# A change to a kernel

A Trainium2 kernel in raw Bass. Each change is traced through the code before it is run; then its result is given, and at the end why.

## The inputs

From the reference program:

~~~python
D_MODEL = 1024
BATCH = 1
SEQ = 256
DEPTH = 2
N_HEADS = 16
HEAD_DIM = D_MODEL // N_HEADS
ROPE_THETA = 10000.0
NORM_EPS = 1e-6
PLE_DIM = 256
N_MIXERS = 2
N_MOBA_LAYERS = (DEPTH + 1) // 2
N_NSA_LAYERS = DEPTH // 2
NEG_INF = -1e30
FORCE_SCORE = 1e30
MOBA_BLOCK = 256
MOBA_TOPK = 3
MOBA_Q_CHUNK = 16
MOBA_IN = 4 * D_MODEL
NSA_KV_GROUPS = 4
NSA_HEADS_PER_GROUP = N_HEADS // NSA_KV_GROUPS
NSA_KV_DIM = NSA_KV_GROUPS * HEAD_DIM
NSA_N_BRANCH = 3
CMP_LEN = 32
CMP_STRIDE = 16
CMP_HIDDEN = 4 * HEAD_DIM
SEL_BLOCK = 64
SEL_TOPN = 16
WINDOW = 512
NSA_Q_CHUNK = 64
NSA_IN = D_MODEL + 2 * NSA_N_BRANCH * NSA_KV_DIM + NSA_N_BRANCH * N_HEADS + D_MODEL
DEPTH_2 = 1
CHUNK = 64
MIX_WIDTH = D_MODEL
LRU_WIDTH = MIX_WIDTH // 2
LRU_BLOCKS = 8
LRU_BLOCK = LRU_WIDTH // LRU_BLOCKS
CONV_WIDTH = 4
LRU_C = 8.0
ATT_WIDTH = MIX_WIDTH - LRU_WIDTH
ATT_HEADS = 8
ATT_HEAD_DIM = ATT_WIDTH // ATT_HEADS
LEFT_CHUNKS = 8
BAND_CHUNKS = LEFT_CHUNKS + 1
REL_CLIP = 128
MEM_LEN = 256
def setup_inputs(seed=0):
    out = dict(first_inputs(seed))
    for name, value in second_inputs(seed + 1).items():
        if name != "x":
            out[name + "_2"] = value
    return out
def setup_inputs(seed=0):
    import zlib
    import numpy as np
    out = dict(_drawn_inputs(seed))
    spreads = {}
    factors = {'norm_gain': 6.655,
     'moba_q_gain': 8.0,
     'moba_k_gain': 8.0,
     'nsa_q_gain': 8.0,
     'nsa_k_gain': 8.0,
     'ple_gate_gain': 64.0,
     'gate_a_b_2': 64.0,
     'gate_x_b_2': 64.0,
     'norm_grp_a_2': 30.632,
     'norm_grp_b_2': 32.336,
     'norm_cross_2': 8.0,
     'norm_mem_2': 8.0,
     'norm_ffn_2': 28.376,
     'norm_final_2': 7.966,
     'norm_mix_2': 8.0,
     'conv_b_2': 8.0,
     'expert_u_2': 2.77}
    for name, (base, spread) in spreads.items():
        noise = np.random.default_rng([zlib.crc32(name.encode()), seed]).standard_normal(out[name].shape)
        drawn = base * np.exp(spread * noise) if base else spread * noise
        out[name] = __import__('jax').numpy.asarray(drawn.astype(out[name].dtype))
    for name, factor in factors.items():
        out[name] = (out[name] * factor).astype(out[name].dtype)
    return out
~~~

## The kernel

This version passes the check below. Parts that the changes do not touch are left out, as marked.

~~~python
import numpy as np
import concourse.bass as bass
from concourse import mybir
from contextlib import ExitStack
FP32 = mybir.dt.float32
F32R = mybir.dt.float32r
U32 = mybir.dt.uint32
ALU = mybir.AluOpType
ACT = mybir.ActivationFunctionType
AX = mybir.AxisListType
P = 128
T = 256
TT = T // P
D = 1024
KT = D // P
CW = 512
HEADS, HD = 16, 64
# ... lines 18 to 23 left out
NCMP, CMP_LEN, CMP_STRIDE = 15, 32, 16
# ... lines 25 to 32 left out
SCALE = HD ** -0.5
# ... lines 34 to 47 left out
def taken_before(c, who):
    return 2 * sum(1 for s in TAKER[:max(c, 0)] if s == who)
# ... lines 50 to 63 left out
FRT, NFRT = columns(bias=8 * 256, wp=2 * 2048, w2=256, glw=8 * 48, bd=2 * 4 * 128)
def build(nc, x_d, mem_d, keep_d, tab_d, sml_d, frt_d, final_d, w_d, sk_d, ex_d, out_d):
    ctx = ExitStack()
    with ctx:
# ... lines 68 to 79 left out
        sc8 = sb("sc8", [P, 200])
        gact = sb("gact", [P, 2, T])
        ghi = sb("ghi", [P, 2, T], F32R)
        glo = sb("glo", [P, 2, T], F32R)
        x = xw[:, :].rearrange("p (t n) -> p t n", t=TT)
        idxT = xw[:, 0:3 * T].rearrange("p (s t) -> p s t", s=3)
        onehot = raw[:, :, :].rearrange("p a (b s j n) -> p (a b) s j n", b=2, s=2, j=4)
        slots = [raw[:, 0, :], raw[:, 1, :], arena[:, 0:UNIT], arena[:, UNIT:2 * UNIT]]
        xslots = [raw[:, 0, :], raw[:, 1, :], xw[:, :]]
        base = 2 * UNIT
        R = arena[:, base:base + 8192]
        rows = R.rearrange("p (t n) -> p t n", t=TT)
        QT = arena[:, base + 8192:base + 10240].rearrange("p (b t) -> p b t", t=T)
        KTb = arena[:, base + 10240:base + 12288].rearrange("p (b t) -> p b t", t=T)
        OR = arena[:, base + 12288:base + 14336].rearrange("p (t n) -> p t n", t=TT)
        S = arena[:, base + 14336:base + 16384]
        at_tab = base + 16384
        tab = arena[:, at_tab:at_tab + NTAB]
# ... lines 98 to 106 stand in the diff
            return tb(name, SML, sml)
        def fr(name):
            return frt[:, FRT[name][0]:FRT[name][1]]
        ident = tb("ident", KEEP, keep)
        half_of = tb("half")
        cosT = tb("cos").rearrange("p (t d) -> p t d", t=TT)
        sinT = tb("sin").rearrange("p (t d) -> p t d", t=TT)
        cmp_mask = tb("cmp_mask").rearrange("p (t g n) -> p t g n", t=TT, g=GROUPS)
        pT = sm("pT").rearrange("p (l k t) -> p l k t", l=2, k=2)
        wp = fr("wp").rearrange("p (l k n) -> p l k n", l=2, k=2)
        w2 = fr("w2").rearrange("p (v k n) -> p v k n", v=2, k=2)
        glw = fr("glw").rearrange("p (k n) -> p k n", k=KT)
        bd = fr("bd").rearrange("p (g b n) -> p g b n", g=2, b=4)
        bias = fr("bias").rearrange("p (h n) -> p h n", h=8)
        ss, var, root, rinv, tmp = (sc8[:, 16 * i:16 * i + 16] for i in range(5))
        mx = sc8[:, 80:84]
        sums = sc8[:, 84:96]
        rsum = sc8[:, 192:196]
# ... lines 125 to 131 left out
        sq = [S[:, 1024 * i:1024 * i + 1024].rearrange("p (t n) -> p t n", t=TT) for i in range(2)]
        bank = [ctx.enter_context(nc.psum_tensor(f"bank{i}", [P, 512], FP32)) for i in range(8)]
# ... lines 134 to 140 left out
        piece_lo = [sem(f"piece_lo{u}") for u in range(4)]
# ... lines 142 to 147 left out
        proj_done, takenA, takenV = sem("proj_done"), sem("takenA"), sem("takenV")
# ... lines 149 to 151 left out
        s_done, m_ready, p_ready, pt_done, pt_ready, o_done, o_taken = (
            sem(n) for n in ("s_done", "m_ready", "p_ready", "pt_done", "pt_ready", "o_done", "o_taken"))
# ... lines 154 to 176 left out
        def keys(parity, b, odd, nk):
            return (odd[b] if parity else KTb[:, b, :])[:, 0:nk]
        def group(jobs, out, gates=None):
            return dict(jobs=jobs, out=out, gates=gates)
        def groups_moba():
            for h0 in range(0, HEADS, 4):
                for t in range(TT):
                    nk = P * (t + 1)
                    jobs = []
                    for h in range(h0, h0 + 4):
                        b = h // 2
                        jobs.append(dict(q=[QT[:, b, P * t:P * t + P]], k=[keys(h % 2, b, odd_moba, nk)], nk=nk,
                                         mask=tb("causal")[:, 256 - nk:256], scale=SCALE,
                                         v=[rows[:, kb, 2048 + HD * h:2048 + HD * h + HD] for kb in range(t + 1)]))
                    yield group(jobs, OR[:, t, HD * h0:HD * h0 + 4 * HD].rearrange("p (j d) -> p j d", j=4))
        def groups_nsa():
            for g in range(GROUPS):
                a = g // 2
                for r in range(4):
                    h = 4 * g + r
                    for t in range(TT):
                        q = [QT[:, 4 * a + r, P * t:P * t + P]]
                        nk = P * (t + 1)
                        jobs = [dict(q=q, k=[keys(g % 2, 4, odd_nsa, P)], nk=P, mask=cmp_mask[:, t, g, :], scale=SCALE,
                                     v=[KTb[:, 5, 64:128]])]
                        for br, col in ((1, 1792), (2, 2304)):
                            jobs.append(dict(q=q, k=[keys(g % 2, 2 * (br - 1) + a, odd_nsa, nk)], nk=nk,
                                             mask=tb("causal")[:, 256 - nk:256], scale=SCALE,
                                             v=[rows[:, kb, col + HD * g:col + HD * g + HD] for kb in range(t + 1)]))
                        yield group(jobs, OR[:, t, HD * h:HD * h + HD], gl[:, t, 3 * h:3 * h + 3])
        vmix = arena[:, base + 11264:base + 12288].rearrange("p (t n) -> p t n", t=TT)
        def groups_chunk():
            for h0 in range(0, 8, 4):
                for t in range(TT):
                    nk = P * (t + 1)
                    jobs = []
                    for h in range(h0, h0 + 4):
                        b = h // 2
                        jobs.append(dict(q=[QT[:, b, P * t:P * t + P]], k=[keys(h % 2, b, odd_mix, nk)], nk=nk,
                                         mask=bias[:, h, 256 - nk:256], scale=SCALE,
                                         v=[vmix[:, kb, HD * h:HD * h + HD] for kb in range(t + 1)]))
                    yield group(jobs, OR[:, t, 512 + HD * h0:512 + HD * h0 + 4 * HD].rearrange("p (j d) -> p j d", j=4))
        vmem = R[:, 0:2048].rearrange("p (t n) -> p t n", t=TT)
        def groups_mem():
            for h0 in range(0, MEM_HEADS, 2):
                for t in range(TT):
                    jobs = [dict(q=[QT[:, 2 * h + k, P * t:P * t + P] for k in range(2)],
                                 k=[KTb[:, 2 * h + k, :] for k in range(2)], nk=T, mask=tb("zeros"),
                                 scale=MEM_HD ** -0.5,
                                 v=[vmem[:, kb, MEM_HD * h:MEM_HD * h + MEM_HD] for kb in range(2)])
                            for h in range(h0, h0 + 2)]
                    yield group(jobs, OR[:, t, MEM_HD * h0:MEM_HD * h0 + 2 * MEM_HD].rearrange("p (j d) -> p j d", j=2))
        PHASES, FIRST_JOB, n_groups, n_jobs = [], [], 0, 0
        for groups in (groups_moba, groups_nsa, groups_chunk, groups_mem):
            FIRST_JOB.append(n_jobs)
            PHASES.append([])
            for g in groups():
                for slot, j in enumerate(g["jobs"]):
# ... lines 235 to 240 stand in the diff
        def destinations(c):
            s, i = RUN[c], c - first_of(RUN[c])
            if s == "nsa_z":
                return [rows[:, t, 2560 + CW * i:2560 + CW * i + CW] for t in range(TT)]
            if s in ("moba_in", "nsa_in"):
                at = [0, 512, 1024, 1536, 2048, 2560, 3072, 3584][i]
                if s == "nsa_in" and i == 0:
                    return [twice[:, t, :].rearrange("p (g b d) -> p g b d", b=2, d=HD) for t in range(TT)]
                if s == "nsa_in" and i < 3:
                    at = [1024, 0, 512][i]
                return [rows[:, t, at:at + CW] for t in range(TT)]
            if s == "mix_in":
                if i == 4:
                    return [vmix[:, t, :] for t in range(TT)]
                if i == 0:
                    return [xpad[:, 2 * j:2 * j + 2, 3:259] for j in range(2)]
                dst = {1: gg, 2: QT, 3: KTb}[i]
# ... lines 258 to 287 left out
        sel = OR.rearrange("p t n -> p (t n)").rearrange("p (j k) -> p j k", k=16)
        V16 = tab[:, 0:512].rearrange("p (t b n) -> p t b n", t=TT, b=16)
        I16u = tab[:, 512:1024].bitcast(U32).rearrange("p (t b n) -> p t b n", t=TT, b=16)
        TS = S[:, 768:896].rearrange("p (h n) -> p h n", h=PH)
        POS = S[:, 896:1024].bitcast(U32).rearrange("p (h n) -> p h n", h=PH)
        K1u = S[:, 1024:1152].bitcast(U32)
        K2u = S[:, 1152:1280].bitcast(U32)
        K1 = S[:, 1280:1408]
        K2 = S[:, 1408:1536]
        POSf = S[:, 640:768]
        SEL = S[:, 1536:1920].rearrange("p (s n) -> p s n", s=3)
        E = S[:, 1920:2048].rearrange("p (h n) -> p h n", h=PH)
        FT = [b.rearrange("p t n -> p (t n)").rearrange("p (a m) -> p a m", a=16) for b in (OR, KTb)]
# ... lines 301 to 304 left out
        def tr_rows(src, out, gain):
            for t in range(TT):
                for h in range(2):
                    yield dict(blocks=[src[:, t, P * (4 * h + b):P * (4 * h + b) + P] for b in range(4)],
                               at=(slice(None), slice(4 * h, 4 * h + 4), slice(P * t, P * t + P)),
                               out=out[:, 4 * h:4 * h + 4, P * t:P * t + P],
                               gain=None if gain is None else sm(gain)[:, 4 * h:4 * h + 4], rows=t + 1)
# ... lines 312 to 328 left out
        def tr_y():
            for t in range(TT):
                yield dict(blocks=[la[:, b, P * t:P * t + P] for b in range(4)],
                           out=OR[:, t, 0:512].rearrange("p (b n) -> p b n", b=4), gain=None, rows=1)
# ... lines 333 to 338 left out
        SPLIT = dict(norm0="moba_in", mix="mix_in", grp="mix_out", mem="mem_k", cross="mem_q", mem_o="mem_o", ffn="query")
        TR = [("norm0", list(tr_rows(x, hT, "norm0")), 2),
              ("moba_q", list(tr_rows(rows, QT, None)), 2),
              ("moba_k", list(tr_moba_k()), 2),
              ("nsa_q", list(tr_nsa_q()), 1),
              ("nsa_k", list(tr_nsa_k()), 1),
              ("cmp_k", list(tr_cmp_k()), 1),
              ("mix", list(tr_rows(OR, hT, "mix")), 2),
              ("y", list(tr_y()), 1),
              ("grp", list(tr_rows(OR, hT, "grp")), 2),
              ("mem", list(tr_rows(OR, hT, "mem")), 2),
              ("cross", list(tr_rows(OR, hT, "cross")), 2),
              ("mem_o", list(tr_rows(OR, hT, None)), 2),
              ("ffn", list(tr_rows(OR, hT, "ffn")), 2),
              ("sel0", list(tr_sel(0)), 1),
              ("sel1", list(tr_sel(1)), 1)]
        NAMES = [n for n, _, _ in TR]
# ... lines 356 to 362 stand in the diff
            return 4 * PIECES.index(name)
        def nth(name):
            return PIECES.index(name) + 1
        FEEDS = dict(moba_o="moba_out", ple0="ple0", norm1="nsa_in", nsa_o="nsa_out", ple1="ple1")
        def units_before(name):
            return 2 * first_of(FEEDS[name])
        def pieces_of_silu(phase):
            return 4 * phase
        def piece_ends(phase, u):
            return len(PHASES[phase]) * (u + 1) // 4 - 1
        def tr_base(name):
            i = NAMES.index(name)
            return sum(len(g) for _, g, _ in TR[:i]), sum(r for _, _, r in TR[:i])
        def tr_all(name):
            return tr_base(name)[0] + len(TR[NAMES.index(name)][1])
        final = arena[:, 0:D]
        yout = arena[:, D:D + TT * D].rearrange("p (t n) -> p t n", t=TT)
# ... lines 380 to 393 left out
        def _(sp_):
# ... lines 395 to 407 left out
            for u in range(RING, 2 * NCHUNK):
                if u == RING + 4:
                    sp_.dma_start(frt, frt_d).then_inc(frt_loaded, 16)
                if u == 2 * first_of("mem_k"):
                    sp_.wait_ge(tr_done, tr_all("grp"))
                    sp_.wait_ge(y_ready, 1)
                    sp_.dma_start(OR, mem_d).then_inc(mem_loaded, 16)
                if u == 2 * first_of("query"):
                    sp_.wait_ge(o_done, FIRST_JOB[3] + len(PHASES[3]))
                    sp_.dma_start(subk.rearrange("p b n -> p (b n)"), sk_d).then_inc(sk_loaded, 16)
                load(u)
            for i in range(NA):
                if i < 2:
                    sp_.wait_ge(lo_ready, len(SPLIT_UNITS) - 3)
                elif i < 4:
# ... lines 423 to 467 left out
        def _(pe):
            mm = nc.tensor.matmul
            def transposes(name):
                groups, signals = tr_base(name)
                for i, g in enumerate(TR[NAMES.index(name)][1]):
# ... lines 473 to 476 left out
                    for b, src in enumerate(g["blocks"]):
                        last = nc.tensor.transpose(bank[4 + n % 2][:, P * b:P * b + P], src, ident)
                    last.then_inc(tr_done, 1)
            def piece(name, u):
                p = piece_of(name, u)
                for b in range(2):
                    for t in range(TT):
                        k = 2 * u + b
                        last = nc.tensor.transpose(p["bank"][:, T * b + P * t:T * b + P * t + P],
                                                   p["src"][:, t, P * k:P * k + P], ident)
                last.then_inc(piece_done, 1)
            def products(out, hi_pairs, lo_pairs, lo_wait):
                for k, (lhs, rhs) in enumerate(hi_pairs):
                    mm(out, lhs, rhs, start=(k == 0), stop=False)
                lo_wait()
                for k, (lhs, rhs) in enumerate(lo_pairs):
                    last = mm(out, lhs, rhs, start=False, stop=(k == len(lo_pairs) - 1))
                return last
            def unit_of_pieces(c, name, last_piece):
                wh, wl = (w[:, 0, :].rearrange("p (k n) -> p k n", k=KT) for w in (whi, wlo))
                def pair(w, h, ks, first=False, final=False):
                    for j in range(2):
                        for k in ks:
                            last = mm(bank[2 * (c % 2) + j][:, 0:UC], h[:, k, P * j:P * j + P], w[:, k, :],
                                      start=first and k == 0, stop=final and k == KT - 1)
                    return last
                pe.wait_ge(hi_ready, split_before(2 * c) + 1)
                for u in range(4):
                    pe.wait_ge(piece_hi[u], nth(name))
                    pair(wh, hThi, (2 * u, 2 * u + 1), first=True)
# ... lines 507 to 510 left out
                for u in range(4):
                    pe.wait_ge(piece_lo[u], nth(name))
                    last = pair(wh, hTlo, (2 * u, 2 * u + 1), final=True)
                last.then_inc(proj_done, 1)
            def unit_by_tokens(c, half, inner):
# ... lines 516 to 519 left out
                for j in range(2):
                    if j == 1 and inner is not None:
                        inner()
                    for i, (w, h) in enumerate(((wh, hThi), (wl, hThi), (wh, hTlo))):
                        for k in range(KT):
                            last = mm(bank[2 * (c % 2) + half][:, UC * j:UC * j + UC], h[:, k, P * j:P * j + P], w[:, k, :],
                                      start=(i == 0 and k == 0), stop=(i == 2 and k == KT - 1))
                last.then_inc(proj_done, 1)
            def project(c, between=None, pieces=None, inner=None):
                if c >= 2:
                    if taken_before(c - 1, "A"):
                        pe.wait_ge(takenA, taken_before(c - 1, "A"))
                    if taken_before(c - 1, "V"):
                        pe.wait_ge(takenV, taken_before(c - 1, "V"))
                for half in range(2):
                    u = 2 * c + half
                    if half == 1 and between is not None:
                        between()
                    if half == 0 and pieces is not None:
# ... lines 539 to 548 left out
                    for i, j in order:
# ... lines 550 to 552 left out
                        if i == 2 and stage[0] is not None:
# ... lines 554 to 556 left out
                        for k in range(KT):
                            first, final = i == 0 and k == 0, i == 2 and k == KT - 1
                            if c in ACROSS:
                                last = mm(bank[2 * (c % 2) + half][:, T * j:T * j + T], w[:, k, P * j:P * j + P],
                                          h[:, k, :], start=first, stop=final)
                            else:
                                last = mm(bank[2 * (c % 2) + j][:, UC * half:UC * half + UC],
                                          h[:, k, P * j:P * j + P], w[:, k, :], start=first, stop=final)
# ... lines 565 to 572 left out
            def ple(layer, last_piece, following=None):
# ... lines 574 to 578 left out
                for t in range(TT):
                    for k in range(2):
                        last = mm(bank[6 + t][:, :], pT[:, layer, k, P * t:P * t + P], wp[:, layer, k, 0:CW],
                                  start=(k == 0), stop=(k == 1))
                    last.then_inc(ple_done, 1)
                def second_products():
                    for half in range(2):
                        pe.wait_ge(ple_taken, taken + 1 + half)
                        at = slice(CW + UC * half, CW + UC * half + UC)
                        for t in range(TT):
                            for k in range(2):
                                last = mm(bank[6 + half][:, UC * t:UC * t + UC], pT[:, layer, k, P * t:P * t + P],
# ... lines 591 to 593 left out
                        piece(following, 0)
                        piece(following, 1)
                def third_piece():
                    if following:
                        pe.wait_ge(ple_taken, taken + 3)
                        piece(following, 2)
                project(c + 1, second_products, inner=third_piece)
            def added(name, following, last_piece):
                c = first_of(name)
                project(c, pieces=({"moba_out": "moba_o", "nsa_out": "nsa_o"}[name], last_piece))
                def two_pieces():
                    for u in range(2):
                        pe.wait_ge(takenV, taken_before(c + 1, "V"))
                        piece(following, u)
                def third_piece():
                    pe.wait_ge(takenV, taken_before(c + 1, "V") + 1)
                    piece(following, 2)
# ... lines 611 to 645 stand in the diff
                        nb = j["nk"] // P
                        dv = j["v"][0].shape[-1]
                        for b in range(nb):
                            last = mm(bank[2 + j["number"] % 2][:, dv * j["slot"]:dv * (j["slot"] + 1)], PTsb[n % 2][:, b, :], j["v"][b], start=(b == 0),
                                      stop=(b == nb - 1))
                        last.then_inc(o_done, 1)
            pe.wait_ge(tab_loaded, 32)
            transposes("norm0")
            activations("norm0")
            project_all("moba_in")
            pe.wait_ge(roped, 4)
            transposes("moba_q")
            transposes("moba_k")
            pe.wait_ge(tr_taken, tr_all("moba_k"))
            pe.wait_ge(takenA, taken_before(first_of("moba_out"), "A"))
            attention(0, "moba_o")
            def last_gated(phase, name):
                pe.wait_ge(silu_ready, pieces_of_silu(phase) + 4)
                piece(name, 3)
            def last_added(name, following):
                pe.wait_ge(takenV, taken_before(first_of(name) + 2, "V"))
# ... lines 667 to 670 left out
            pe.wait_ge(piece_lo[2], nth("moba_o"))
# ... lines 672 to 674 left out
            for i in range(5):
                project(c + i, pieces=("norm1", lambda: last_ple(0, "norm1")) if i == 0 else None)
                if i == 0:
                    pe.wait_ge(hT_kept, 4)
                    for t in range(TT):
                        for k in range(KT):
                            last = mm(bank[6][:, 48 * t:48 * t + 48], hT[:, k, P * t:P * t + P], glw[:, k, :],
                                      start=(k == 0), stop=(k == KT - 1))
                    last.then_inc(gl_done, 1)
                if i >= 1:
                    pe.wait_ge(takenA, taken_before(c + 1, "A"))
# ... lines 686 to 693 left out
            for v in range(2):
                c = first_of("cmp") + v
                pe.wait_ge(dup_taken, 2 * GROUPS * (v + 1))
                pe.wait_ge(takenA, taken_before(c - 1, "A"))
                for half in range(2):
# ... lines 699 to 701 left out
                    for a in range(8):
                        last = mm(bank[2 * (c % 2)][:, 0:256], FT[v][:, 8 * half + a, :], w[:, a, :],
# ... lines 704 to 715 left out
            for v in range(2):
                pe.wait_ge(hidT_ready, v + 1)
                for b in range(2):
                    last = mm(bank[6 + v][:, 256:256 + HD], hidT[v][:, P * b:P * b + P], w2[:, v, b, :], start=(b == 0), stop=(b == 1))
# ... lines 720 to 735 left out
            for g in range(2):
                if g == 1:
                    pe.wait_ge(u_ready, 1)
                for b in range(4):
                    last = mm(high[b], bd[:, g, b, :], xc[:, b, :], start=True, stop=True)
# ... lines 741 to 744 left out
            pe.wait_ge(takenA, taken_before(first_of("mix_out"), "A"))
# ... lines 746 to 757 left out
            pe.wait_ge(takenA, taken_before(first_of("mem_o"), "A"))
# ... lines 759 to 765 left out
            for q in range(5):
                if q < 4:
                    project(first_of("query") + q)
                if q > 0:
                    pe.wait_ge(takenA, taken_before(first_of("query") + q, "A"))
                    for t in range(TT):
# ... lines 772 to 774 left out
                        for b in range(4 * q - 4, 4 * q):
                            last = mm(bank[6 + n % 2][:, P * (b % 4):P * (b % 4) + P], QP[:, b, P * t:P * t + P],
                                      subk[:, b, :], start=True, stop=True)
                        last.then_inc(sc_done, 1)
            for t in range(TT):
                for h in range(2):
                    last = mm(bank[2 * t + h][:, :], ident, x[:, t, CW * h:CW * h + CW], start=True, stop=False,
# ... lines 782 to 798 left out
            def w_group(r, b, ge, at):
# ... lines 800 to 804 left out
                for j in range(4):
                    last = mm(wbank[b][:, P * j:P * j + P], onehot[:, r, 0, j, :], onehot[:, r, 1, j, :],
# ... lines 807 to 814 left out
            def out_part(j, t, final):
                b, half = v_at(j)
                for h in range(2):
                    at = slice(half.start + CW * h, half.start + CW * h + CW)
                    tok = slice(P * t, P * t + P)
                    for i, (g, w) in enumerate(((ghi, whi), (ghi, wlo), (glo, whi))):
                        last = mm(bank[2 * t + h][:, :], g[:, j % 2, tok], w[:, b, at], start=False,
# ... lines 822 to 851 left out
        def _(pool):
            G = nc.gpsimd
            before = {2 * first_of(chunk) + (2 if first_of(chunk) else 1): stage for stage, chunk in SPLIT.items()}
            for s, u in enumerate(SPLIT_UNITS):
                if u in before:
                    n0 = parts_before(before[u])
                    for i, g in enumerate(TR[NAMES.index(before[u])][1][:2]):
                        pool.wait_ge(hThi_ready, n0 + i + 1)
# ... lines 860 to 879 left out
        def _(act):
# ... lines 881 to 890 left out
            def squares(src, width, parts=1, scratch=S):
                for t in range(TT):
                    for q in range(parts):
                        last = A(scratch[:, 0:width], src[:, t, width * q:width * q + width], ACT.Square,
# ... lines 895 to 910 left out
            def take(c, func=ACT.Copy, scale=1.0, split_first=True):
                if c not in ACROSS and split_first:
                    split_on(c)
                for j, dst in enumerate(destinations(c)):
# ... lines 915 to 917 left out
                    src = bank[2 * (c % 2) + j][:, :]
                    if c in ROPED:
# ... lines 920 to 922 left out
                        A(sq[n % 2][:, j, 0:ROPE_COLS[n]], src[:, 0:ROPE_COLS[n]], ACT.Square,
                          scale=scale[:, j:j + 1]).then_inc(sq_ready, 1)
                    if c == first_of("nsa_in"):
                        src = src.rearrange("p (g d) -> p g d", d=HD).unsqueeze(2).to_broadcast([P, 8, 2, HD])
                    if c in ACROSS:
                        src = src.rearrange("p (b t) -> p b t", b=2)
                    if c == first_of("mix_in") + 3:
                        A(dst, src, func, scale=half_of[:, 0:1])
                        A(QT[:, 4 + 2 * j:6 + 2 * j, :], src, func, scale=half_of[:, 1:2]).then_inc(takenA, 1)
                    else:
                        A(dst, src, func, scale=scale if isinstance(scale, float) else scale[:, j:j + 1]).then_inc(takenA, 1)
            def piece_hi_act(name, u):
                p = piece_of(name, u)
                act.wait_ge(piece_done, pieces_before(name) + u + 1)
                act.wait_ge(proj_done, units_before(name))
# ... lines 938 to 940 left out
            def take_ple(layer, following):
                c = first_of(f"ple{layer}")
                take(c, ACT.Tanh, x_scale2)
                for half in range(2):
# ... lines 945 to 948 left out
                    last.then_inc(takenA, 1)
# ... lines 950 to 955 left out
            def split_added(name, following):
                split_on(first_of(name))
                split()
                piece_hi_act(following, 0)
                piece_hi_act(following, 2)
                split()
            def take_all(name, func=ACT.Copy, scale=1.0):
                for c in range(first_of(name), first_of(name) + RUN.count(name)):
                    take(c, func, scale)
            def last_gates(phase, i):
                if phase == 0 and i in (1, 2, 3, 4):
                    at = 256 * (i - 1)
                    A(rows[:, :, 1024 + at:1280 + at], rows[:, :, 3072 + at:3328 + at], ACT.Tanh, scale=0.5).then_inc(z_ready, 1)
                if phase == 1 and i in (4, 8, 12, 16):
                    at = CW + P * ((i - 4) // 4)
                    last = A(rows[:, :, at:at + P], rows[:, :, 2560 + at:2560 + at + P], ACT.Tanh, scale=0.5)
                    if i == 16:
# ... lines 973 to 979 stand in the diff
                        j, n = jobs[i], n0 + i
# ... lines 981 to 990 stand in the diff
                        A(PTsb[n % 2][:, 0:j["nk"] // P, :],
                          bank[4 + n % 2][:, 0:j["nk"]].rearrange("p (b q) -> p b q", q=P), ACT.Copy).then_inc(pt_ready, 1)
            act.wait_ge(x_loaded, 16)
            squares(x, D, scratch=OR[:, 0])
            split()
            split()
            roots(2)
            act.wait_ge(lam_v, 1)
            A(sp[:, 1, :], sp[:, 0, :], ACT.Exp, scale=-1.0).then_inc(lam_a, 1)
            act.wait_ge(lam_v, 2)
            A(sp[:, 3, :], sp[:, 2, :], ACT.Ln).then_inc(lam_a, 1)
            act.wait_ge(scale_ready, 1)
            for c in range(8):
                take(c, scale=x_scale)
            act.wait_ge(takenA, taken_before(first_of("moba_out"), "A"))
            act.wait_ge(tr_done, tr_all("moba_k"))
            attention(0)
            split_added("moba_out", "ple0")
            act.wait_ge(takenV, taken_before(first_of("ple0"), "V"))
            squares(x, D, scratch=OR[:, 0])
# ... lines 1011 to 1014 left out
            squares(x, D, scratch=OR[:, 0])
            roots(2)
            act.wait_ge(scale_ready, 3)
            for i in range(5):
                take(first_of("nsa_in") + i, scale=x_scale, split_first=(i < 4))
                if i == 0:
                    act.wait_ge(gl_done, 1)
                    for t in range(TT):
                        last = A(gl[:, t, :], bank[6][:, 48 * t:48 * t + 48], ACT.Exp, scale=x_scale2[:, t:t + 1])
# ... lines 1024 to 1036 left out
            act.wait_ge(takenA, taken_before(first_of("nsa_z") + 1, "A"))
            A(rows[:, :, 0:CW], rows[:, :, 2560:2560 + CW], ACT.Tanh, scale=0.5)
            act.wait_ge(cmp_done, 1)
            A(S[:, 0:HD], bank[6][:, 256:256 + HD], ACT.Square, accum_out=ss[:, 0:1]).then_inc(sq_ready, 1)
            take(first_of("nsa_z") + 1, scale=x_scale)
            act.wait_ge(takenA, taken_before(first_of("nsa_out"), "A"))
            attention(1)
            split_added("nsa_out", "ple1")
            act.wait_ge(takenV, taken_before(first_of("ple1"), "V"))
            squares(x, D, scratch=OR[:, 0])
# ... lines 1047 to 1057 left out
            def gate(g):
                act.wait_ge(ri_done, g + 1)
                for b in range(4):
                    last = A(high[b], high[b], ACT.Tanh, scale=0.5, bias=sp[:, 4 + g, b:b + 1])
# ... lines 1062 to 1067 left out
            for j in range(2):
                last = A(low2[j], la[:, 2 * j:2 * j + 2, :], ACT.Exp, scale=-2.0)
# ... lines 1070 to 1079 left out
            squares(OR, 512, 2)
# ... lines 1081 to 1083 left out
            squares(OR, D)
            roots(2)
            split_on(first_of("mix_out") + 1)
            act.wait_ge(takenV, taken_before(first_of("mem_k"), "V"))
# ... lines 1088 to 1095 left out
            act.wait_ge(takenV, taken_before(first_of("query"), "V"))
# ... lines 1097 to 1116 left out
            for i in range(NA):
# ... lines 1118 to 1120 left out
                if i in E_AT:
                    act.wait_ge(top_ready, E_AT.index(i) + 1)
                    A(E, E, ACT.Exp).then_inc(g_exp, 1)
# ... lines 1124 to 1155 left out
            def finish_tile(i, ge, g):
# ... lines 1157 to 1160 left out
                if g is not None or i >= 2:
# ... lines 1162 to 1164 left out
            def iteration(i, ge, g):
                if g is not None or i >= 2:
# ... lines 1167 to 1195 left out
        def _(dve):
# ... lines 1197 to 1212 left out
            def row_norm(src, dst, width, parts, signal=rows_ready):
# ... lines 1214 to 1216 left out
                for t in range(TT):
                    for q in range(parts):
                        at = slice(width * q, width * q + width)
                        last = V.tensor_scalar(dst[:, t, at], src[:, t, at], rinv[:, parts * t + q:parts * t + q + 1],
# ... lines 1221 to 1228 left out
            def take_transposed(name):
                n0 = tr_base(name)[0]
                for i, g in enumerate(TR[NAMES.index(name)][1]):
                    n = n0 + i
                    nb = len(g["blocks"])
                    dve.wait_ge(tr_done, n + 1)
                    src = bank[4 + n % 2][:, 0:P * nb].rearrange("p (b q) -> p b q", b=nb)
                    if "odd" in g:
                        V.tensor_scalar(g["out"], src, half_of[:, 0:1], None, ALU.mult)
                        if len(g["odd"].shape) == 4:
                            src = src.rearrange("p (a b) q -> p a b q", a=2)
                        V.tensor_scalar(g["odd"], src, half_of[:, 1:2], None, ALU.mult).then_inc(tr_taken, 1)
                    elif g["gain"] is None:
                        V.tensor_copy(g["out"], src).then_inc(tr_taken, 1)
                    else:
                        V.tensor_tensor(g["out"], src, g["gain"].unsqueeze(2).to_broadcast([P, nb, P]),
# ... lines 1245 to 1269 left out
            def rope_chunk(n, at):
# ... lines 1271 to 1279 left out
                dve.wait_ge(takenA, taken_before(c + 1, "A"))
# ... lines 1281 to 1298 left out
            def piece_hi_dve(name, u):
                p = piece_of(name, u)
                dve.wait_ge(piece_done, pieces_before(name) + u + 1)
                dve.wait_ge(proj_done, units_before(name))
                if p["gain"] is None:
# ... lines 1304 to 1307 left out
            def piece_lo_dve(name, u):
                p = piece_of(name, u)
                dve.wait_ge(piece_hi[u], nth(name))
                if p["gain"] is None:
                    V.tensor_tensor(hTlo[:, p["at"]], p["out"], hThi[:, p["at"]], ALU.subtract).then_inc(piece_lo[u], 1)
                else:
                    for b in range(2):
                        last = V.scalar_tensor_tensor(hTlo[:, 2 * u + b, :], p["out"][:, b], p["gain"][:, b:b + 1],
                                                      hThi[:, 2 * u + b, :], ALU.mult, ALU.subtract)
                    last.then_inc(piece_lo[u], 1)
            def gate_factor(phase, u):
                zcol, at = ((3072, 1024), (2560, 0))[phase]
                dve.wait_ge(z_ready, u + 1 if phase == 0 else 5)
                th = rows[:, :, at + 256 * u:at + 256 * u + 256]
                step(V.scalar_tensor_tensor(th, th, 1.0, rows[:, :, zcol + 256 * u:zcol + 256 * u + 256], ALU.add, ALU.mult))
            def silu(phase, u):
                at = (1024, 0)[phase]
                o = OR[:, :, 256 * u:256 * u + 256]
                V.scalar_tensor_tensor(o, o, 0.5, rows[:, :, at + 256 * u:at + 256 * u + 256],
                                       ALU.mult, ALU.mult).then_inc(silu_ready, 1)
            def gated_piece(phase, name, i):
                for u in range(4):
                    n = piece_ends(phase, u)
                    if i == n - 3:
# ... lines 1332 to 1344 stand in the diff
                def ended(i):
                    if not (0 <= i < len(jobs) and jobs[i]["ends"]):
                        return None
                    j = jobs[i]
                    k, dv, at = len(j["group"]["jobs"]), j["v"][0].shape[-1], 4 * (j["number"] % 3)
                    return (j, j["group"]["gates"], rsum[:, 0:k], sums[:, at:at + k],
                            bank[2 + j["number"] % 2][:, 0:k * dv].rearrange("p (j d) -> p j d", j=k),
                            gact[:, 0, 0:min(k * dv, T)].rearrange("p (j d) -> p j d", j=k))
# ... lines 1353 to 1363 stand in the diff
                            issue(V.reciprocal(factor, total))
                        else:
                            issue(V.tensor_scalar(factor, total, 1e-30, None, ALU.max))
                    if second and second[1] is not None:
                        j, gates, factor, total, o, weighted = second
                        dve.wait_ge(vchain, count[0])
                        issue(V.tensor_tensor(factor, factor, gates, ALU.mult))
                    if i < len(jobs):
# ... lines 1372 to 1380 stand in the diff
                        dve.wait_ge(vchain, count[0])
                    if first and first[1] is not None:
                        j, gates, factor, total, o, weighted = first
# ... lines 1384 to 1390 stand in the diff
                        j, gates, factor, total, o, weighted = third
                        dve.wait_ge(o_taken, j["number"] + 1)
                        issue(V.tensor_reduce(j["group"]["out"], weighted.rearrange("p j d -> p d j"), AX.X, ALU.add))
                    if name is not None:
                        gated_piece(phase, name, i)
                dve.wait_ge(o_taken, jobs[-1]["number"] + 1)
                dve.wait_ge(vchain, count[0])
                if name is not None:
                    silu(phase, 3)
                    piece_hi_dve(name, 3)
                    piece_lo_dve(name, 3)
            def add_by_units(name, following):
                c = first_of(name)
                dve.wait_ge(proj_done, 2 * c + 2)
                for t in range(TT):
                    V.tensor_tensor(x[:, t, 0:CW], x[:, t, 0:CW], bank[2 * (c % 2) + t][:, :], ALU.add).then_inc(takenV, 1)
                def add_unit(half):
                    dve.wait_ge(proj_done, 2 * c + 3 + half)
# ... lines 1409 to 1418 left out
                dve.wait_ge(takenV, taken_before(c + 2, "V"))
            def add_to_x(name):
# ... lines 1421 to 1426 left out
                dve.wait_ge(takenV, taken_before(first_of(name) + 2, "V"))
            def ple(layer, following=None):
                c = first_of(f"ple{layer}")
                def combine(n, b, g, to):
                    dve.wait_ge(ple_done, 4 * layer + n + 1)
                    dve.wait_ge(takenA, taken_before(c, "A") + n + 1)
# ... lines 1433 to 1492 left out
            def blocks(n):
# ... lines 1494 to 1496 left out
                for b in range(2):
                    lo = slice(HD * b, HD * b + HD)
                    full = bank[6][lo, T * (n % 2) + b:T * (n % 2) + b + 1]
                    src = bass.AP(full.tensor, full.offset, [full.ap[0], [2, 16], [CMP_STRIDE, NCMP]])
                    V.tensor_tensor(FT[v][lo, :, 32 * g:32 * g + NCMP], src,
# ... lines 1502 to 1521 left out
            step(V.tensor_tensor(S[:, HD:2 * HD], turned, cosg, ALU.mult))
# ... lines 1523 to 1525 left out
            V.tensor_tensor(twin[:, :, 0:32], S[:, HD:HD + 32].unsqueeze(1).to_broadcast([P, 2, 32]),
                            turned[:, 32:64].unsqueeze(1).to_broadcast([P, 2, 32]), ALU.add)
            step(V.tensor_tensor(twin[:, :, 32:64], S[:, HD + 32:2 * HD].unsqueeze(1).to_broadcast([P, 2, 32]),
# ... lines 1529 to 1537 left out
            row_norm(x, OR, D, 1)
            take_transposed("mix")
            dve.wait_ge(frt_loaded, 16)
            last = V.scalar_tensor_tensor(bias, bias, 1.0 / SCALE, tb("chunk_mask").unsqueeze(1).to_broadcast([P, 8, 256]),
# ... lines 1542 to 1546 left out
            dve.wait_ge(takenA, taken_before(c + 1, "A"))
# ... lines 1548 to 1578 left out
            dve.wait_ge(takenA, taken_before(c + 2, "A"))
# ... lines 1580 to 1585 left out
            row_norm(OR, OR, 512, 2)
            take_transposed("grp")
            row_norm(OR, OR, D, 1)
            add_to_x("mix_out")
            take_transposed("mem")
            row_norm(x, OR, D, 1)
# ... lines 1592 to 1596 left out
            row_norm(x, OR, D, 1)
            take_transposed("ffn")
            def top16(src, values, index):
                n = len(src)
                for i in range(n):
                    last = V.max(values[i][:, 0:8], src[i])
                step(last)
                for i in range(n):
                    last = V.max_index(index[i][:, 0:8], values[i][:, 0:8], src[i])
                step(last)
                for i in range(n):
                    last = V.match_replace(src[i], values[i][:, 0:8], src[i], -3e38)
                step(last)
                for i in range(n):
                    last = V.max(values[i][:, 8:16], src[i])
                step(last)
                for i in range(n):
                    last = V.max_index(index[i][:, 8:16], values[i][:, 8:16], src[i])
# ... lines 1615 to 1698 left out
            def finish_tile(i, ge, weights, g=None):
                ge(a_gelu, i + 1)
                V.tensor_tensor(gact[:, i % 2, :], gact[:, i % 2, :], weights, ALU.mult).then_inc(g_ready, 1)
                if g is not None or i >= 2:
# ... lines 1703 to 1707 left out
            def iteration(i, ge, g):
                if g is not None or i >= 2:
# ... lines 1710 to 1712 left out
                if i > 0:
                    finish_tile(i - 1, ge, Wg[:, T * (i - 1):T * i] if g is None
# ... lines 1715 to 1780 left out
def kernel(**inputs):
# ... lines 1782 to 1823 left out
    put_front("bias", f["rel_bias_2"][0][:, np.clip(q + P - k, -128, 128) + 128].transpose(1, 0, 2))
# ... lines 1825 to 1846 left out
~~~

## The check

Each version is built for the chip and then run in the instruction-level simulator with its race detector on. The run must end, and the outputs must be finite and agree with the reference within bounds. A version can fail by a data race, a semaphore race, a deadlock, NaN or inf, wrong values, a read of memory that it has not written, or a refusal by the build. The simulator fills memory that was never written with NaN and refuses most reads of bytes that still belong to an earlier tile. The race detector takes semaphore waits and drains, with what follows from them, as order. Queue order serves between TensorE's matmuls and transposes, except in the row-tile case below; on another engine it does not order a compute instruction's write after an earlier compute instruction's read, whatever the distance. It also counts as data races, when nothing orders them, two engines on one PSUM bank and 32-partition quadrant, reads included; two matmuls from different row tiles of one tiling mode into one bank and quadrant; and two Pool instructions in which different Q7 cores both read or both write the same 16 partitions, the cores being counted from each operand's start partition. A wait on an engine's compute instruction covers its earlier compute instructions. Most reads of SBUF or PSUM bytes last written under another tensor's name are refused, padding included.

## Change 1, to the kernel above

~~~diff
--- before.py
+++ after.py
@@ -98,9 +98,9 @@
         sml = arena[:, at_tab + NTAB:at_tab + NTAB + NSML]
         frt = arena[:, at_tab + NTAB + NSML:at_tab + NTAB + NSML + NFRT]
         hT = S.rearrange("p (k t) -> p k t", k=KT)
-        Msb = [S[:, 256 * i:256 * i + 256] for i in range(2)]
-        Psb = [S[:, 512 + 256 * i:768 + 256 * i] for i in range(3)]
-        PTsb = [S[:, 1280 + 256 * i:1536 + 256 * i].rearrange("p (b q) -> p b q", b=2) for i in range(2)]
+        Msb = [S[:, 256 * i:256 * i + 256] for i in range(3)]
+        Psb = [S[:, 768 + 256 * i:1024 + 256 * i] for i in range(3)]
+        PTsb = [S[:, 1536 + 256 * i:1792 + 256 * i].rearrange("p (b q) -> p b q", b=2) for i in range(2)]
         def tb(name, r=TAB, t=tab):
             return t[:, r[name][0]:r[name][1]]
         def sm(name):
@@ -235,6 +235,10 @@
                     PHASES[-1].append(dict(j, group=g, number=n_groups, slot=slot, ends=(slot == len(g["jobs"]) - 1)))
                     n_jobs += 1
                 n_groups += 1
+        def score_bank(phase, i):
+            return bank[(6, 7, 1)[i % 3] if phase < 3 else 6 + i % 2]
+        def scores_ahead(phase):
+            return 3 if phase < 3 else 2
         def sum_of(j):
             at = 4 * (j["number"] % 3) + j["slot"]
             return sums[:, at:at + 1]
@@ -356,7 +360,7 @@
         def piece_of(name, u):
             src, gain = {"moba_o": (OR, None), "nsa_o": (OR, None), "ple0": (x, "ple_gain0"), "norm1": (x, "norm1"),
                          "ple1": (x, "ple_gain1")}[name]
-            b = bank[(0, 1, 0, 4)[u] if src is OR else 4 + u]
+            b = bank[(0, 0, 0, 4)[u] if src is OR else 4 + u]
             return dict(src=src, bank=b, out=b[:, :].rearrange("p (b q) -> p b q", b=2), at=slice(2 * u, 2 * u + 2),
                         gain=None if gain is None else sm(gain)[:, 2 * u:2 * u + 2])
         def pieces_before(name):
@@ -611,35 +615,35 @@
                 project(c + 1, two_pieces, inner=third_piece)
             def gated_piece(phase, name, i):
                 for u in range(3):
-                    if i == piece_ends(phase, u) + 7:
-                        if u == 0:
-                            pe.wait_ge(takenA, taken_before(units_before(name) // 2, "A"))
-                        if u == 2:
-                            pe.wait_ge(piece_lo[0], nth(name))
+                    if i == piece_ends(phase, u) + 8:
+                        if u > 0:
+                            pe.wait_ge(piece_lo[u - 1], nth(name))
                         pe.wait_ge(silu_ready, pieces_of_silu(phase) + u + 1)
                         piece(name, u)
             def attention(phase, name=None):
                 jobs, n0 = PHASES[phase], FIRST_JOB[phase]
-                for i in range(len(jobs) + 3):
+                for i in range(len(jobs) + 4):
                     if name is not None:
                         gated_piece(phase, name, i)
                     if i < len(jobs):
                         j, n = jobs[i], n0 + i
-                        if n >= 2:
-                            pe.wait_ge(m_ready, n - 1)
+                        if i >= scores_ahead(phase):
+                            pe.wait_ge(m_ready, n - scores_ahead(phase) + 1)
+                        elif n > 0:
+                            pe.wait_ge(m_ready, n0)
                         for k in range(len(j["q"])):
-                            last = mm(bank[6 + n % 2][:, 0:j["nk"]], j["q"][k], j["k"][k], start=(k == 0),
+                            last = mm(score_bank(phase, i)[:, 0:j["nk"]], j["q"][k], j["k"][k], start=(k == 0),
                                       stop=(k == len(j["q"]) - 1))
                         last.then_inc(s_done, 1)
-                    if 0 <= i - 2 < len(jobs):
-                        j, n = jobs[i - 2], n0 + i - 2
+                    if 0 <= i - 3 < len(jobs):
+                        j, n = jobs[i - 3], n0 + i - 3
                         pe.wait_ge(p_ready, n + 1)
                         for b in range(j["nk"] // P):
                             last = nc.tensor.transpose(bank[4 + n % 2][:, P * b:P * b + P],
                                                        Psb[n % 3][:, P * b:P * b + P], ident)
                         last.then_inc(pt_done, 1)
-                    if i >= 3:
-                        j, n = jobs[i - 3], n0 + i - 3
+                    if i >= 4:
+                        j, n = jobs[i - 4], n0 + i - 4
                         pe.wait_ge(pt_ready, n + 1)
                         if j["slot"] == 0 and j["number"] >= 2:
                             pe.wait_ge(o_taken, j["number"] - 1)
@@ -973,7 +977,7 @@
                         last.then_inc(z_ready, 1)
             def attention(phase):
                 jobs, n0 = PHASES[phase], FIRST_JOB[phase]
-                for i in range(len(jobs) + 2):
+                for i in range(len(jobs) + 3):
                     if phase < 2:
                         last_gates(phase, i)
                     if i < len(jobs):
@@ -981,10 +985,10 @@
                         act.wait_ge(m_ready, n + 1)
                         if n >= 3:
                             act.wait_ge(pt_done, n - 2)
-                        A(Psb[n % 3][:, 0:j["nk"]], Msb[n % 2][:, 0:j["nk"]], ACT.Exp, bias=mx[:, n % 4:n % 4 + 1],
+                        A(Psb[n % 3][:, 0:j["nk"]], Msb[n % 3][:, 0:j["nk"]], ACT.Exp, bias=mx[:, n % 4:n % 4 + 1],
                           scale=-1.0, accum_out=sum_of(j)).then_inc(p_ready, 1)
-                    if i >= 2:
-                        j, n = jobs[i - 2], n0 + i - 2
+                    if i >= 3:
+                        j, n = jobs[i - 3], n0 + i - 3
                         act.wait_ge(pt_done, n + 1)
                         if n >= 2:
                             act.wait_ge(o_done, n - 1)
@@ -1332,13 +1336,13 @@
                         gate_factor(phase, u)
                     if u == 3:
                         continue
-                    if i == n + 5:
+                    if i == n + 6:
                         dve.wait_ge(o_taken, PHASES[phase][n]["number"] + 1)
                         dve.wait_ge(vchain, count[0])
                         silu(phase, u)
-                    if i == n + 9:
+                    if i == n + 10:
                         piece_hi_dve(name, u)
-                    if i == n + 10:
+                    if i == n + 11:
                         piece_lo_dve(name, u)
             def attention(phase, name=None):
                 jobs, n0 = PHASES[phase], FIRST_JOB[phase]
@@ -1353,11 +1357,11 @@
                 def issue(ins):
                     count[0] += 1
                     ins.then_inc(vchain, 1)
-                for i in range(len(jobs) + 4):
-                    first, second, third = ended(i - 2), ended(i - 3), ended(i - 4)
+                for i in range(len(jobs) + 5):
+                    first, second, third = ended(i - 3), ended(i - 4), ended(i - 5)
                     if first:
                         j, gates, factor, total, o, weighted = first
-                        dve.wait_ge(p_ready, n0 + i - 1)
+                        dve.wait_ge(p_ready, n0 + i - 2)
                         if j["number"] > 0:
                             dve.wait_ge(o_taken, j["number"])
                         if gates is None:
@@ -1372,9 +1376,9 @@
                         j, n = jobs[i], n0 + i
                         c = n % 4
                         dve.wait_ge(s_done, n + 1)
-                        if n >= 2:
-                            dve.wait_ge(p_ready, n - 1)
-                        V.tensor_tensor_reduce(out=Msb[n % 2][:, 0:j["nk"]], in0=bank[6 + n % 2][:, 0:j["nk"]],
+                        if n >= 3:
+                            dve.wait_ge(p_ready, n - 2)
+                        V.tensor_tensor_reduce(out=Msb[n % 3][:, 0:j["nk"]], in0=score_bank(phase, i)[:, 0:j["nk"]],
                                                in1=j["mask"], scale=-j["scale"], scalar=1e29 * j["scale"],
                                                op0=ALU.add, op1=ALU.min, accum_out=mx[:, c:c + 1]).then_inc(m_ready, 1)
                     if first or second or third:
@@ -1384,7 +1388,7 @@
                         issue(V.reciprocal(factor, factor))
                     if second:
                         j, gates, factor, total, o, weighted = second
-                        dve.wait_ge(o_done, n0 + i - 2)
+                        dve.wait_ge(o_done, n0 + i - 3)
                         V.tensor_tensor(j["group"]["out"] if gates is None else weighted, o,
                                         factor.unsqueeze(2).to_broadcast(list(o.shape)), ALU.mult).then_inc(o_taken, 1)
                     if third and third[1] is not None:
~~~

### Trace

1. The hunks in order.
 - S layout: `Msb` becomes three 256-column slots at 0..768, `Psb` three at 768..1536, `PTsb` two at 1536..2048.
 - `score_bank` is new: banks 6, 7, 1 by `i % 3` in phases 0 to 2, and 6 + i%2 in phase 3. `scores_ahead` is 3 or 2.
 - `piece_of`: pieces read from OR use banks 0, 0, 0, 4 instead of 0, 1, 0, 4.
 - PE `gated_piece`: +7 becomes +8, the `takenA` wait at u == 0 goes, and u > 0 waits `piece_lo[u - 1]`.
 - PE `attention`: new `m_ready` waits, transposes at i-3, products at i-4.
 - ACT `attention`: `Msb[n % 3]`, copies at i-3.
 - DVE `gated_piece`: +6, +10, +11.
 - DVE `attention`: ended at i-3, i-4, i-5, `p_ready` n-2, `o_done` n0+i-3.

2. S layout. The three ranges end at 768, 1536 and 2048 and do not overlap; S is 2048 wide. Operands remain ordinary fp32 SBUF views. Does an Msb slot get rewritten under its reader? Before writing slot n%3, DVE waits `p_ready` ≥ n-2, which is the Exp of job n-3, the slot's last reader. `Psb[n % 3]` is guarded by `pt_done` ≥ n-2, again job n-3. `PTsb[n % 2]` is guarded by `o_done` ≥ n-1, job n-2. All three close.

3. Progress, early trips of phase 0.
 - PE i=0,1,2 issues scores to banks 6, 7, 1, needing only `m_ready` ≥ 0.
 - At i=3 it waits `m_ready` ≥ 1 and reuses bank 6, whose reader was job 0. It then waits `p_ready` ≥ 1 and transposes job 0.
 - ACT at i=3 does Exp 3, needing `m_ready` 4 and `pt_done` ≥ 1, then copies job 0. DVE's job 3 needs `p_ready` ≥ 1. Both are available.
 - PE at i=4 needs `m_ready` ≥ 2 and `p_ready` ≥ 2, then `pt_ready` ≥ 1 for the product of job 0.

 Middle trip i=20: scores need job 17's reduce, transposes need job 17's Exp, and the product needs job 16's copy, issued by ACT at its trip 19. Tail of phase 0: 32 jobs, PE trips to 35, where the product is job 31. ACT's trips end at 34 with the copy of 31. No cycle appears.

4. DVE end-of-group steps. A group ending at e has `first` at trip e+3, waiting `p_ready` ≥ n0+e+1, which is job e. `second` at e+4 waits `o_done` ≥ n0+e+1, job e again. Do the three sums slots last? With two-job groups (phase 3) the slot is rewritten from job e+5. That Exp needs `m_ready` for e+5, which DVE issues after its trip e+3. `mx[n % 4]` is rewritten after `p_ready` n+2 of the later numbering, past its reader. These hold.

5. Gated pieces, phase 0. `piece_ends` gives 7, 15, 23. DVE's `silu` comes at 13, 21, 29, PE pieces at 15, 23, 31, `piece_hi_dve` at 17, 25, 33, `piece_lo_dve` at 18, 26, 34. PE's u=1 at 23 waits `piece_lo[0]`, produced at DVE trip 18; u=2 at 31 waits `piece_lo[1]`, from 26. Bank 0 is therefore read out before each rewrite. DVE's loop runs to trip 36, so 34 is reached.

6. Bank 1 as a score bank, phase 0. The previous user is chunk 6 (banks 0 and 1, since `2 * (c % 2) + j`). PE prints `pe.wait_ge(takenA, taken_before(first_of("moba_out"), "A"))` directly before `attention(0, "moba_o")`. That line orders ACT's read before the score of job 2. In this phase the removed wait at u == 0 asked for the same count.

7. Bank 1, phase 2. PE prints a wait on `taken_before(first_of("mix_out"), "A")` ahead of the hidden lines in which that attention falls. Whether `high` or `low2` uses bank 1 is not printed; nothing rests on it. Phase 3 keeps to banks 6 and 7.

8. Bank 1, phase 1. Chunk numbers: moba_in 0..7, moba_out 8, 9, ple0 10, 11, nsa_in 12..16. On ACT, `cmp_done` is waited before `take(first_of("nsa_z") + 1, ...)`. If nsa_z preceded cmp, the second cmp unit's wait `taken_before(c - 1, "A")` would need that take and could not finish. So cmp is 17, 18 and nsa_z is 19, 20. Chunk 20 is even, hence in banks 0 and 1, and ACT reads bank 1 in `take` with j=1.

9. What orders that read before PE's phase-1 score of local job 2, in bank 1? At i=2, `scores_ahead` is 3, so the branch is `pe.wait_ge(m_ready, n0)` with n0=32: all of phase 0, nothing of phase 1. The first `p_ready` wait of the phase comes at i=3, after the score is issued. Only that later wait carries ACT's `act.wait_ge(takenA, taken_before(first_of("nsa_out"), "A"))`.

10. Could the key path order it? The compressed keys depend on ACT's Square of bank 6 and its `sq_ready`. On ACT the printed run is Square, then the take of chunk 20, then its wait, then `attention(1)`. Nothing between take and attention signals DVE except the take's own `takenA`. `project(20)` waits only for chunks up to 18. So PE's transposes of cmp_k can finish while chunk 20 is still being taken.

11. The old code first wrote bank 1 in this phase as piece u=1, after the generic `takenA` wait at u == 0 and after many `pt_ready` waits. Both protections lie behind the new write at i=2. PE lines 720 to 735 are left out, so a `takenA` wait just before `attention(1, ...)` cannot be excluded. The printed lines contain none, and the diff adds none.

12. Hardware sense: the Trainium skill's PSUM page says a TensorE write and a ScalarE read on one bank and quadrant collide at any address, so the semaphore must guard the bank. Here the bytes themselves also overlap: columns 0..128 of the score fall inside the 512 read by the take.

13. Weighing. Slots, counts and the piece chain close. The open place is phase 1, local job 2: a matmul into bank 1 unordered with ACT's take of chunk 20. No competing fault was found, and a hang seems unlikely. The forecast is a data race on bank 1, with doubt only from the omitted PE lines.

Verdict before the run: it fails with a data race (chance of passing: 25 in 100).

### Result

The version failed with a data race.

~~~text
PsumBankConflict: PSUM bank conflict (core 0): PE WRITE(bank1) and the earlier Activation READ(bank1) both use PSUM bank 1, partitions 0-31, and nothing orders them: the earlier instruction is Activation instruction #187 and engine PE is only synchronized with Activation instructions through #183.
Prior Instruction I-9335 : ACT Activation wait:S[proj_done]>=42 out=[dt.float32@arena_set+11264:[[32768, 128], [1, 512]]] in=[dt.float32@bank1_set:[[512, 128], [1, 512]], 0, dt.float32@sc8_set+197:[[200, 128], [1, 1]], 0] func=ActivationFunctionType.Copy  update:S[takenA]++1
Current Instruction I-2919 :  PE Matmult wait:S[m_ready]>=32 out=[dt.float32@bank1_set:[[512, 128], [1, 128]]] in=[dt.float32@arena_set+14848:[[32768, 128], [1, 128]], dt.float32@arena_set+12288:[[32768, 128], [1, 128]]] start_tensor_calc=True stop_tensor_calc=True tile_size=(128, 128) tile_position=(0, 0)  update:S[s_done]++1
~~~

## Trying a fix

Steps 9 to 11 found this: I-2919, waiting `m_ready` ≥ 32, is the phase 1 score in bank 1; Activation I-9335 is the take reading it. The repair must order local job 2 behind that take; `p_ready` ≥ `n0 + 1` does so in each three-bank phase.

~~~diff
--- before.py
+++ after.py
@@ -632,4 +632,6 @@
                         elif n > 0:
                             pe.wait_ge(m_ready, n0)
+                        if phase < 3 and i == 2:
+                            pe.wait_ge(p_ready, n0 + 1)
                         for k in range(len(j["q"])):
                             last = mm(score_bank(phase, i)[:, 0:j["nk"]], j["q"][k], j["k"][k], start=(k == 0),
~~~

ACT issues the phase's first Exp after its take of chunk 20, so waiting for that Exp covers the bank 1 read before job 2 is scored. The Exp needs only job 0's score and reduce, so no cycle arises. Three score banks and the deeper pipeline stay. The main risk is a second fault in left-out lines, perhaps a user of bank 1 near phase 2; the same wait covers ACT and DVE reads made before their attention. Chance of passing: 84 in 100.

The patched version passed the check.

The run confirms that this wait clears the bank 1 conflict; the patched version was not run on a chip. It cures the fault but adds more order than needed: job 2's score in phases 0 to 2 waits for the Exp of job 0, also in phase 0, where a `takenA` wait already stood. "The Exp needs only job 0's score and reduce" is false: from n = 3 it also waits `pt_done` ≥ n - 2, already met.

## Why change 1 failed

The rule stands in the Trainium skill's PSUM page: a TensorE write and a ScalarE read must be ordered per bank and quadrant. Before change 1 scores kept to banks 6 and 7, and the first phase 1 write to bank 1 was piece 1, after the `takenA` wait at u == 0. On a chip the two can collide, or the score can overwrite unread projection columns; not run.

The trace in hindsight. The forecast was right, with the right cause. Step 9 decided it, with step 8's chunk count.

Step 11 is inexact in "Both protections lie behind the new write at i=2". The `pt_ready` waits do, from i = 4, but the diff removes the `takenA` wait at u == 0; in the earlier code it stood at i = 23 + 7 = 30.

Steps 7 and 11 left open what the left-out PE lines hold, and step 8 inferred the unprinted chunk order. The message settles the last two: its `proj_done` count of 42 is 2·20 + 2, chunk 20's, and the order that PE had with ACT stopped short of the take, so no hidden wait covered it. Step 7's "nothing rests on it" is unsupported: if `high` or `low2` uses bank 1, those accesses too must be ordered before the phase 2 score in it. For phase 2 the pass shows no conflict in the patched version, where the new wait stands too; it does not show whether phase 2 needed it.

To carry over. When a rotation gains a PSUM bank, find for each phase the bank's last reads and writes by other engines and what orders them before the first new write; a run-ahead of three can put that write before the wait that used to imply it.
